# Reworked end of the expert value product: deferred last row blocks per output chunk, moved gathered-token merge, and epsilon folded into the RMS step

A Trainium2 kernel in Tile, reviewed for correctness before it was run.

## The reference

~~~python
import jax, jax.numpy as jnp
from jax import lax
import numpy as np
D_MODEL = 1024
BATCH = 1
SEQ = 256
DEPTH = 2
HEAD_DIM = 64
ROT_DIM = HEAD_DIM // 4
ROPE_THETA = 500000.0
NSA_HEADS = 8
NSA_KV_HEADS = 2
NSA_GROUP = NSA_HEADS // NSA_KV_HEADS
CMP_LEN = 32
CMP_STRIDE = 16
CMP_HID = 2 * HEAD_DIM
SLC_LEN = 64
SLC_TOPN = 16
WIN = 512
MOBA_HEADS = 8
MOBA_BLOCK = 256
MOBA_TOPK = 3
Q_CHUNK = 64
PEER_HEADS = 8
PEER_NKEYS = 128
PEER_EXPERTS = PEER_NKEYS * PEER_NKEYS
PEER_QDIM = 256
PEER_TOPK = 16
PEER_CHUNK = 128
RMS_EPS = 1e-6
NEG = -1e30
SEL_FORCE = 1e4
NSA_Q = NSA_HEADS * HEAD_DIM
NSA_KV = NSA_KV_HEADS * HEAD_DIM
MOBA_W = MOBA_HEADS * HEAD_DIM
IN_COLS = NSA_Q + 6 * NSA_KV + 3 * NSA_HEADS + 3 * MOBA_W + 2 * D_MODEL
kernel_name = "hybrid_nsa_moba_peer_adaln"
def rms_norm(x, g):
    xf = x.astype(jnp.float32)
    y = xf * lax.rsqrt(jnp.mean(xf * xf, axis=-1, keepdims=True) + RMS_EPS)
    return (y * g.astype(jnp.float32)).astype(x.dtype)
def partial_rope(x, pos):
    half = ROT_DIM // 2
    inv = ROPE_THETA ** (-jnp.arange(half, dtype=jnp.float32) / half)
    ang = pos.astype(jnp.float32)[:, None] * inv[None, :]
    cos = jnp.cos(ang)[None, :, None, :].astype(x.dtype)
    sin = jnp.sin(ang)[None, :, None, :].astype(x.dtype)
    x1, x2, rest = x[..., :half], x[..., half:ROT_DIM], x[..., ROT_DIM:]
    return jnp.concatenate([x1 * cos - x2 * sin, x2 * cos + x1 * sin, rest], axis=-1)
def masked_softmax(s, mask):
    s = jnp.where(mask, s.astype(jnp.float32), NEG)
    m = jnp.max(s, axis=-1, keepdims=True)
    p = jnp.where(mask, jnp.exp(s - m), 0.0)
    return p / jnp.maximum(jnp.sum(p, axis=-1, keepdims=True), 1e-30)
def split_cols(x, sizes):
    out, o = [], 0
    for n in sizes:
        out.append(x[..., o:o + n])
        o += n
    return out
def nsa_compress(k, pe, w1, w2):
    b, s = k.shape[:2]
    nc = (s - CMP_LEN) // CMP_STRIDE + 1
    idx = jnp.arange(nc)[:, None] * CMP_STRIDE + jnp.arange(CMP_LEN)[None, :]
    blk = k[:, idx] + pe[None, None, :, None, :]
    blk = jnp.transpose(blk, (0, 1, 3, 2, 4)).reshape(b, nc, NSA_KV_HEADS, CMP_LEN * HEAD_DIM)
    return jax.nn.gelu(blk @ w1) @ w2
def nsa_attention(q_rot, q_raw, kc, vc, ks, vs, kw, vw, gates):
    b, s = q_rot.shape[:2]
    nc = kc.shape[1]
    ns = s // SLC_LEN
    n_sel = min(SLC_TOPN, ns)
    scale = HEAD_DIM ** -0.5
    c_start = jnp.arange(nc) * CMP_STRIDE
    cmp_end = c_start + CMP_LEN - 1
    s_start = jnp.arange(ns) * SLC_LEN
    overlap = jnp.maximum(
        jnp.minimum(c_start[:, None] + CMP_LEN, s_start[None, :] + SLC_LEN)
        - jnp.maximum(c_start[:, None], s_start[None, :]), 0).astype(jnp.float32) / CMP_LEN
    ks_blk = ks.reshape(b, ns, SLC_LEN, NSA_KV_HEADS, HEAD_DIM).transpose(0, 3, 1, 2, 4)
    vs_blk = vs.reshape(b, ns, SLC_LEN, NSA_KV_HEADS, HEAD_DIM).transpose(0, 3, 1, 2, 4)
    kw_pad = jnp.pad(kw, ((0, 0), (WIN, 0), (0, 0), (0, 0)))
    vw_pad = jnp.pad(vw, ((0, 0), (WIN, 0), (0, 0), (0, 0)))
    bi = jnp.arange(b)[:, None, None, None]
    hi = jnp.arange(NSA_KV_HEADS)[None, :, None, None]
    blk_id = jnp.arange(ns)
    def chunk(i):
        s0 = i * Q_CHUNK
        t = s0 + jnp.arange(Q_CHUNK)
        qr = lax.dynamic_slice_in_dim(q_rot, s0, Q_CHUNK, 1).reshape(b, Q_CHUNK, NSA_KV_HEADS, NSA_GROUP, HEAD_DIM)
        qu = lax.dynamic_slice_in_dim(q_raw, s0, Q_CHUNK, 1).reshape(b, Q_CHUNK, NSA_KV_HEADS, NSA_GROUP, HEAD_DIM)
        g = lax.dynamic_slice_in_dim(gates, s0, Q_CHUNK, 1)
        sc = jnp.einsum('bqkgd,bckd->bkgqc', qu, kc).astype(jnp.float32) * scale
        p_c = masked_softmax(sc, cmp_end[None, :] <= t[:, None])
        o_c = jnp.einsum('bkgqc,bckd->bqkgd', p_c.astype(vc.dtype), vc)
        imp = jnp.einsum('bkgqc,cn->bkqn', p_c, overlap)
        cur = t // SLC_LEN
        valid = blk_id[None, :] <= cur[:, None]
        forced = (blk_id[None, :] == 0) | (blk_id[None, :] == cur[:, None]) | (blk_id[None, :] == cur[:, None] - 1)
        score = jnp.where(valid, jnp.where(forced, SEL_FORCE, imp), NEG)
        vals, idx = lax.top_k(score, n_sel)
        ok = vals > NEG * 0.5
        kg = ks_blk[bi, hi, idx]
        vg = vs_blk[bi, hi, idx]
        kpos = idx[..., None] * SLC_LEN + jnp.arange(SLC_LEN)
        smask = (ok[..., None] & (kpos <= t[None, None, :, None, None])).reshape(b, NSA_KV_HEADS, 1, Q_CHUNK, n_sel * SLC_LEN)
        ss = jnp.einsum('bqkgd,bkqnld->bkgqnl', qr, kg).reshape(b, NSA_KV_HEADS, NSA_GROUP, Q_CHUNK, n_sel * SLC_LEN)
        p_s = masked_softmax(ss.astype(jnp.float32) * scale, smask)
        p_s = p_s.reshape(b, NSA_KV_HEADS, NSA_GROUP, Q_CHUNK, n_sel, SLC_LEN).astype(vg.dtype)
        o_s = jnp.einsum('bkgqnl,bkqnld->bqkgd', p_s, vg)
        kwc = lax.dynamic_slice_in_dim(kw_pad, s0, WIN + Q_CHUNK, 1)
        vwc = lax.dynamic_slice_in_dim(vw_pad, s0, WIN + Q_CHUNK, 1)
        wpos = s0 - WIN + jnp.arange(WIN + Q_CHUNK)
        wmask = (wpos[None, :] <= t[:, None]) & (wpos[None, :] > t[:, None] - WIN) & (wpos[None, :] >= 0)
        sw = jnp.einsum('bqkgd,bjkd->bkgqj', qr, kwc).astype(jnp.float32) * scale
        p_w = masked_softmax(sw, wmask)
        o_w = jnp.einsum('bkgqj,bjkd->bqkgd', p_w.astype(vwc.dtype), vwc)
        shp = (b, Q_CHUNK, NSA_HEADS, HEAD_DIM)
        return (g[..., 0:1] * o_c.reshape(shp) + g[..., 1:2] * o_s.reshape(shp) + g[..., 2:3] * o_w.reshape(shp))
    out = lax.map(chunk, jnp.arange(s // Q_CHUNK))
    return jnp.transpose(out, (1, 0, 2, 3, 4)).reshape(b, s, NSA_Q)
def moba_attention(q, k, v):
    b, s = q.shape[:2]
    nb = -(-s // MOBA_BLOCK)
    pad = nb * MOBA_BLOCK - s
    n_top = min(MOBA_TOPK, nb)
    scale = HEAD_DIM ** -0.5
    k_pad = jnp.pad(k, ((0, 0), (0, pad), (0, 0), (0, 0)))
    v_pad = jnp.pad(v, ((0, 0), (0, pad), (0, 0), (0, 0)))
    k_blk = k_pad.reshape(b, nb, MOBA_BLOCK, MOBA_HEADS, HEAD_DIM).transpose(0, 3, 1, 2, 4)
    v_blk = v_pad.reshape(b, nb, MOBA_BLOCK, MOBA_HEADS, HEAD_DIM).transpose(0, 3, 1, 2, 4)
    k_mean = jnp.mean(k_blk.astype(jnp.float32), axis=3)
    bi = jnp.arange(b)[:, None, None, None]
    hi = jnp.arange(MOBA_HEADS)[None, :, None, None]
    def chunk(i):
        s0 = i * Q_CHUNK
        t = s0 + jnp.arange(Q_CHUNK)
        cur = s0 // MOBA_BLOCK
        qc = lax.dynamic_slice_in_dim(q, s0, Q_CHUNK, 1)
        gs = jnp.einsum('bqhd,bhnd->bhqn', qc.astype(jnp.float32), k_mean)
        gs = jnp.where(jnp.arange(nb) < cur, gs, NEG)
        vals, idx = lax.top_k(gs, n_top)
        ok = vals > NEG * 0.5
        kg = k_blk[bi, hi, idx]
        vg = v_blk[bi, hi, idx]
        s_sel = jnp.einsum('bqhd,bhqnld->bhqnl', qc, kg).reshape(b, MOBA_HEADS, Q_CHUNK, n_top * MOBA_BLOCK)
        m_sel = jnp.broadcast_to(ok[..., None], (b, MOBA_HEADS, Q_CHUNK, n_top, MOBA_BLOCK)).reshape(b, MOBA_HEADS, Q_CHUNK, n_top * MOBA_BLOCK)
        k_own = lax.dynamic_slice_in_dim(k_pad, cur * MOBA_BLOCK, MOBA_BLOCK, 1)
        v_own = lax.dynamic_slice_in_dim(v_pad, cur * MOBA_BLOCK, MOBA_BLOCK, 1)
        opos = cur * MOBA_BLOCK + jnp.arange(MOBA_BLOCK)
        s_own = jnp.einsum('bqhd,blhd->bhql', qc, k_own)
        m_own = jnp.broadcast_to(opos[None, :] <= t[:, None], (b, MOBA_HEADS, Q_CHUNK, MOBA_BLOCK))
        scores = jnp.concatenate([s_sel, s_own], axis=-1).astype(jnp.float32) * scale
        p = masked_softmax(scores, jnp.concatenate([m_sel, m_own], axis=-1)).astype(v.dtype)
        p_sel = p[..., :n_top * MOBA_BLOCK].reshape(b, MOBA_HEADS, Q_CHUNK, n_top, MOBA_BLOCK)
        p_own = p[..., n_top * MOBA_BLOCK:]
        return jnp.einsum('bhqnl,bhqnld->bqhd', p_sel, vg) + jnp.einsum('bhql,blhd->bqhd', p_own, v_own)
    out = lax.map(chunk, jnp.arange(s // Q_CHUNK))
    return jnp.transpose(out, (1, 0, 2, 3, 4)).reshape(b, s, MOBA_W)
def token_mixer(h, w_in, cmp_pe, cmp_w1, cmp_w2, w_up_nsa, w_up_moba, w_out):
    b, s, _ = h.shape
    pos = jnp.arange(s, dtype=jnp.int32)
    proj = h @ w_in
    sizes = (NSA_Q, NSA_KV, NSA_KV, NSA_KV, NSA_KV, NSA_KV, NSA_KV, 3 * NSA_HEADS,
             MOBA_W, MOBA_W, MOBA_W, D_MODEL, D_MODEL)
    nq, kc, vc, ks, vs, kw, vw, ng, mq, mk, mv, gn, gm = split_cols(proj, sizes)
    nq = nq.reshape(b, s, NSA_HEADS, HEAD_DIM)
    kvh = lambda z: z.reshape(b, s, NSA_KV_HEADS, HEAD_DIM)
    mh = lambda z: z.reshape(b, s, MOBA_HEADS, HEAD_DIM)
    kc = nsa_compress(kvh(kc), cmp_pe[0], cmp_w1[0], cmp_w2[0])
    vc = nsa_compress(kvh(vc), cmp_pe[1], cmp_w1[1], cmp_w2[1])
    nsa_gates = jax.nn.sigmoid(ng).reshape(b, s, NSA_HEADS, 3)
    o_nsa = nsa_attention(partial_rope(nq, pos), nq, kc, vc, partial_rope(kvh(ks), pos), kvh(vs),
                          partial_rope(kvh(kw), pos), kvh(vw), nsa_gates)
    o_moba = moba_attention(partial_rope(mh(mq), pos), partial_rope(mh(mk), pos), mh(mv))
    y = jax.nn.sigmoid(gn) * (o_nsa @ w_up_nsa) + jax.nn.sigmoid(gm) * (o_moba @ w_up_moba)
    return y @ w_out
def peer_ffn(h, wq, k1, k2, u, v):
    b, s, d = h.shape
    half = PEER_QDIM // 2
    tokens = h.reshape(-1, PEER_CHUNK, d)
    def chunk(ht):
        q = (ht @ wq).reshape(PEER_CHUNK, PEER_HEADS, 2, half)
        s1 = jnp.einsum('thd,nd->thn', q[:, :, 0], k1).astype(jnp.float32)
        s2 = jnp.einsum('thd,nd->thn', q[:, :, 1], k2).astype(jnp.float32)
        v1, i1 = lax.top_k(s1, PEER_TOPK)
        v2, i2 = lax.top_k(s2, PEER_TOPK)
        cand = (v1[..., :, None] + v2[..., None, :]).reshape(PEER_CHUNK, PEER_HEADS, PEER_TOPK * PEER_TOPK)
        vals, ci = lax.top_k(cand, PEER_TOPK)
        e = (jnp.take_along_axis(i1, ci // PEER_TOPK, axis=-1) * PEER_NKEYS
             + jnp.take_along_axis(i2, ci % PEER_TOPK, axis=-1))
        gate = jax.nn.softmax(vals, axis=-1).astype(ht.dtype)
        act = jax.nn.gelu(jnp.einsum('td,thkd->thk', ht, u[e]))
        return jnp.einsum('thk,thkd->td', gate * act, v[e])
    return lax.map(chunk, tokens).reshape(b, s, d)
def setup_inputs(seed: int = 0) -> dict:
    key = jax.random.key(seed)
    ks = jax.random.split(key, 20)
    nrm = lambda k, shape, sc: jax.random.normal(k, shape, jnp.float32) * sc
    D = D_MODEL
    return {
        "x": nrm(ks[0], (BATCH, SEQ, D), 1.0),
        "c": nrm(ks[1], (BATCH, D), 1.0),
        "w_ada": nrm(ks[2], (DEPTH, D, 6 * D), 0.5 * D ** -0.5),
        "b_ada": nrm(ks[3], (DEPTH, 6 * D), 0.02),
        "g_attn": 1.0 + nrm(ks[4], (DEPTH, D), 0.02),
        "g_ffn": 1.0 + nrm(ks[5], (DEPTH, D), 0.02),
        "w_in": nrm(ks[6], (DEPTH, D, IN_COLS), D ** -0.5),
        "cmp_pe": nrm(ks[7], (DEPTH, 2, CMP_LEN, HEAD_DIM), 0.1),
        "cmp_w1": nrm(ks[8], (DEPTH, 2, CMP_LEN * HEAD_DIM, CMP_HID), (CMP_LEN * HEAD_DIM) ** -0.5),
        "cmp_w2": nrm(ks[9], (DEPTH, 2, CMP_HID, HEAD_DIM), CMP_HID ** -0.5),
        "w_up_nsa": nrm(ks[10], (DEPTH, NSA_Q, D), NSA_Q ** -0.5),
        "w_up_moba": nrm(ks[11], (DEPTH, MOBA_W, D), MOBA_W ** -0.5),
        "w_out": nrm(ks[12], (DEPTH, D, D), D ** -0.5),
        "peer_wq": nrm(ks[13], (DEPTH, D, PEER_HEADS * PEER_QDIM), D ** -0.5),
        "peer_k1": nrm(ks[14], (DEPTH, PEER_NKEYS, PEER_QDIM // 2), (PEER_QDIM // 2) ** -0.5),
        "peer_k2": nrm(ks[15], (DEPTH, PEER_NKEYS, PEER_QDIM // 2), (PEER_QDIM // 2) ** -0.5),
        "peer_u": nrm(ks[16], (DEPTH, PEER_EXPERTS, D), D ** -0.5),
        "peer_v": nrm(ks[17], (DEPTH, PEER_EXPERTS, D), PEER_HEADS ** -0.5),
        "g_final": 1.0 + nrm(ks[18], (D,), 0.02),
    }
def reference(x, c, w_ada, b_ada, g_attn, g_ffn, w_in, cmp_pe, cmp_w1, cmp_w2, w_up_nsa, w_up_moba,
              w_out, peer_wq, peer_k1, peer_k2, peer_u, peer_v, g_final):
    sc_c = jax.nn.silu(c)
    for l in range(DEPTH):
        mod = sc_c @ w_ada[l] + b_ada[l]
        sh1, sc1, ga1, sh2, sc2, ga2 = jnp.split(mod, 6, axis=-1)
        h = rms_norm(x, g_attn[l]) * (1.0 + sc1[:, None, :]) + sh1[:, None, :]
        x = x + ga1[:, None, :] * token_mixer(h, w_in[l], cmp_pe[l], cmp_w1[l], cmp_w2[l],
                                              w_up_nsa[l], w_up_moba[l], w_out[l])
        h = rms_norm(x, g_ffn[l]) * (1.0 + sc2[:, None, :]) + sh2[:, None, :]
        x = x + ga2[:, None, :] * peer_ffn(h, peer_wq[l], peer_k1[l], peer_k2[l], peer_u[l], peer_v[l])
    return rms_norm(x, g_final)
_drawn_inputs = setup_inputs
def setup_inputs(seed=0):
    import zlib
    import numpy as np
    out = dict(_drawn_inputs(seed))
    spreads = {}
    factors = {'b_ada': 2.944, 'g_attn': 8.0, 'g_ffn': 4.499, 'cmp_pe': 6.523, 'g_final': 2.91}
    for name, (base, spread) in spreads.items():
        noise = np.random.default_rng([zlib.crc32(name.encode()), seed]).standard_normal(out[name].shape)
        drawn = base * np.exp(spread * noise) if base else spread * noise
        out[name] = __import__('jax').numpy.asarray(drawn.astype(out[name].dtype))
    for name, factor in factors.items():
        out[name] = (out[name] * factor).astype(out[name].dtype)
    return out
~~~

## The kernel before

This version passed the check below.

Parts that the change does not touch are left out, as marked.

~~~python
from itertools import chain
import numpy as np
import concourse.bacc as bacc
import concourse.bass as bass
import concourse.tile as tile
from concourse import mybir
from concourse.bass_utils import run_bass_kernel_spmd
F32 = mybir.dt.float32
F32R = mybir.dt.float32r
BF16 = mybir.dt.bfloat16
I32 = mybir.dt.int32
U32 = mybir.dt.uint32
AF = mybir.ActivationFunctionType
OP = mybir.AluOpType
AX = mybir.AxisListType
PSUM = bass.MemoryType.PSUM
D = 1024
SEQ = 256
DEPTH = 2
KC = 8
NT = 2
EPS = 1e-6
NEG = -1e30
SCALE = 0.125
NI = 128
PARTS = ((64, 2), (32, 4))
NG = sum(n for n, _ in PARTS)
ND = SEQ - NG
LOTS = NG
WIDE = 24576
NEXP = 128 * 128
W1 = 13
W2 = 8
UNIT = 1024
PIECES = 10
DEEP = 8
MD = 0
OD = 0
SD = (0, 1, 2)
QROW = 99
ROOMS = 14
AHEAD = QROW - (ROOMS * UNIT + ND - 1) // ND
F0 = 1
PAT = [(0, 2, 1), *[(1, 2, 1)] * 6]
FETCH_PACE = (0.8, 0.8)
SLACK = 1.5
BIAS = 1.2
T_Q = 2.7
T_U = 2.2
PLAN = "PDDD"
NOH = 4
ND_ = 3
NGB = 4
GE = 6
GP = 4
HAND = 9
CUTS = {NI - 6: 1, NI - 3: 2, NI - 2: 3}
V_PACE = (1.25, 8, 0.74)
BG = (1, 0.7)
N0 = 2
C01 = 0
C23 = 1
TH = 4
TL = 3
W4 = 4
CT = 2
SQ = 3
LATE = 0.3
U_W1 = 0
U_CMP = 4
U_KV = 8
U_NQ = 12
U_MQ = 16
U_MK = 20
U_MV = 24
U_GATE = 28
U_UP = 44
U_OUT = 52
U_WQ = 60
U_END = 76
C_ID, C_MASK, C_IOTA, C_COS, C_SIN, C_MC, C_M01, C_SELP, C_SELR, C_I50, C_STK, C_END = np.cumsum(
    [0, 128, 128, 128, 32, 32, 32, 32, 2, 8, 50, NG]).tolist()
V_C = 0
V_L = 8
V_LN = 48 + 8 + 8 + 32
V_GF = V_L + DEPTH * V_LN
V_END = V_GF + 8
S_W2K, S_W2V, S_K1, S_K2, S_NG, S_END = np.cumsum([0, 128, 64, 128, 128, 192]).tolist()
CAND_N = [16 // (a + 1) for a in range(8)]
CAND_OFF = np.cumsum([0] + CAND_N).tolist()
NCAND = CAND_OFF[-1] + 8
def ring_tiles():
    rooms = [*range(ROOMS), *[None] * DEEP]
    last, out = {}, {}
    for n in range(NI):
        while rooms and rooms[0] is not None and n > AHEAD + rooms[0] * UNIT // ND:
            rooms.pop(0)
        b = rooms.pop(0)
        rooms.append(b)
        if b is not None:
            out[n] = (b, last.get(b, -1))
            last[b] = n
    return out
class Build:
    def __init__(self, nc, tc, ctx, a, out):
        self.nc, self.tc, self.a, self.out = nc, tc, a, out
        pool = lambda name, bufs, **k: ctx.enter_context(tc.tile_pool(name=name, bufs=bufs, **k))
        self.cp = pool("const", 1)
        self.big = pool("big", 1)
        self.st = pool("stream", 1)
        self.wk = pool("work", 2)
        self.ps = pool("psum", 8, space=PSUM)
    def bank(self, dt=F32):
        return self.ps.tile([128, 512], dt, name="bank", tag="bank")
    def wide(self):
        return self.big.tile([128, WIDE], F32, name="wide", tag="wide", bufs=1)
    def side(self, dt):
        return self.big.tile([128, 8 * UNIT], dt, name="side", tag="side", bufs=1)
    def load_consts(self):
        nc, cp = self.nc, self.cp
        self.xT = cp.tile([128, KC, SEQ], F32, name="xT")
        self.vec = cp.tile([128, V_END], F32, name="vec")
        self.cst = cp.tile([128, C_END], F32, name="cst")
        self.mod = [cp.tile([128, 48], F32, name=f"mod{l}") for l in range(DEPTH)]
        self.small = [None] * DEPTH
        self.ones = cp.tile([128, 128], F32, name="ones")
        nc.gpsimd.memset(self.ones, 1.0)
        self.epst = cp.tile([128, 1], F32, name="epst")
        nc.gpsimd.memset(self.epst, EPS)
        self.epsd = cp.tile([1, 128], F32, name="epsd")
        nc.gpsimd.memset(self.epsd, EPS * D)
        self.bg = iter(())
        self.subs, self.put_off = [], False
        self.ss = None
        nc.sync.dma_start(self.vec, self.a["vec"])
        nc.sync.dma_start(self.cst, self.a["cst"])
        c = self.vec[:, V_C:V_C + 8]
        e = cp.tile([128, 8], F32, name="silu_e")
        nc.scalar.activation(e, c, AF.Exp, scale=-1.0)
        nc.vector.tensor_scalar(e, e, 1.0, None, op0=OP.add)
        nc.vector.reciprocal(e, e)
        self.sc = cp.tile([128, 8], F32, name="silu_c")
        nc.vector.tensor_mul(self.sc, c, e)
        self.load_sqrt()
        self.ident = self.cst[:, C_ID:C_ID + 128]
        self.iota = self.cst[:, C_IOTA:C_IOTA + 128]
        self.stack = self.cst[:, C_STK:C_STK + NG]
        nc.sync.dma_start(self.xT, self.a["xT"].rearrange("p (k t) -> p k t", k=KC))
        room = self.side(F32)
        self.begin = self.ada_steps(0, (1, 0), [room[:, i * UNIT:(i + 1) * UNIT] for i in range(8)], True)
        self.prepare(0)
        self.next[0](4, -1, most=0)
        next(self.begin)()
        self.S = self.layout_mixer(0)
        for s in self.silu_c():
            s()
        for k in range(KC):
            self.sum_sq(k)()
        for n in range(N0):
            next(self.begin)()
        self.rms_rstd()
        self.identb = cp.tile([128, 128], BF16, name="identb")
        nc.gpsimd.tensor_copy(self.identb, self.ident)
        self.iotab = cp.tile([1, 128], BF16, name="iotab")
        nc.gpsimd.tensor_copy(self.iotab, self.iota[0:1])
        w = 4 * ND_
        self.stepb = cp.tile([128, 128], BF16, name="stepb")
        nc.gpsimd.memset(self.stepb[:, :w], 0.0)
        nc.gpsimd.tensor_sub(self.stepb[:, w:], self.identb[:, w:], self.identb[:, :128 - w])
        self.onesb = cp.tile([1, 128], BF16, name="onesb")
        nc.gpsimd.memset(self.onesb, 1.0)
        self.maskb = cp.tile([128, 256], BF16, name="maskb")
        nc.gpsimd.memset(self.maskb[:, :128], 0.0)
        nc.gpsimd.tensor_copy(self.maskb[:, 128:], self.cst[:, C_MASK:C_MASK + 128])
    def first_norm(self):
        want = self.next[0]
        nc, m, v = self.nc, self.mod[0], self.vec[:, V_L:]
        def before(k, part):
# ... lines 179 to 185 left out
            elif part == 1:
                if 2 * k + 1 >= N0:
                    next(self.begin)()
                nc.vector.tensor_scalar(gs[:, k:k + 1], m[:, 8 + k:9 + k], v[:, 8 + k:9 + k], 1.0, op0=OP.add, op1=OP.add)
                nc.vector.tensor_add(m[:, k:k + 1], m[:, k:k + 1], v[:, k:k + 1])
                nc.vector.tensor_mul(gs[:, k:k + 1], gs[:, k:k + 1], v[:, 48 + k:49 + k])
        gs = self.wk.tile([128, 8], F32, name="gs", tag="gs")
        self.norm_mod(0, 0, before, gs)
        self.load_small(0)
    def silu_c(self):
        nc = self.nc
        ds = {}
        def diag(h):
            ds[h] = []
            for j in range(4):
                if j % 2 == 0:
                    x = self.wk.tile([128, SEQ], F32, name="diag", tag="t2", bufs=3)
                ds[h].append(x[:, j % 2 * 128:j % 2 * 128 + 128])
                nc.vector.tensor_scalar(ds[h][j], self.ident, self.sc[:, 4 * h + j:4 * h + j + 1], None, op0=OP.mult)
        def spread(h):
            p = self.bank()
            for j in range(4):
                nc.tensor.matmul(p[:, j * 128:(j + 1) * 128], self.ones, ds[h][j], start=True, stop=True)
            nc.scalar.activation(self.S["silu"][:, h * 512:(h + 1) * 512], p, AF.Copy)
        for h in range(2):
            yield lambda h=h: diag(h)
            yield lambda h=h: spread(h)
    def load_sqrt(self):
        t = self.wk.tile([128, 1], F32, name="early", tag="early")
        self.nc.scalar.activation(t, self.epst, AF.Abs_reciprocal_sqrt)
    def ada_steps(self, l, parts, bufs, mixed=False):
        nc = self.nc
        todo = [s * 8 + j for s in parts for j in range(8)]
        if mixed:
            todo = [s * 8 + j for j in range(8) for s in parts]
        buf = lambda n: bufs[n % len(bufs)]
        def load(n):
            if n < len(todo):
                nc.sync.dma_start(buf(n), self.a["w_ada"][l, todo[n]])
        def step(n):
            u = todo[n]
            nc.vector.scalar_tensor_tensor(buf(n), buf(n), 1.0, self.S["silu"], op0=OP.mult, op1=OP.mult,
                                           accum_out=self.mod[l][:, u:u + 1])
            load(n + len(bufs))
            if u % 8 == 7 and not mixed:
                b = V_L + l * V_LN
                m = self.mod[l][:, u - 7:u + 1]
                nc.vector.tensor_add(m, m, self.vec[:, b + u - 7:b + u + 1])
        def first():
            for n in range(len(bufs)):
                load(n)
        yield first
        for n in range(len(todo)):
            yield lambda n=n: step(n)
    def tick(self):
        self.due += self.bg_pace
        if self.due >= 1:
            self.due -= 1
            s = next(self.bg, None)
            if s is not None:
                s()
    def sum_sq(self, k, lo=0, hi=SEQ, sq=None):
        if sq is None:
            sq = self.wk.tile([128, SEQ], F32, name="sq", tag="t2", bufs=3)[:, :hi - lo]
        self.nc.scalar.activation(sq, self.xT[:, k, lo:hi], AF.Square)
        return lambda: self.sum_chunk(sq, lo, hi, k)
    def sum_chunk(self, sq, lo, hi, k):
        if self.ss is None:
            self.ss = self.bank()
            self.nc.tensor.matmul(self.ss[:, :SEQ], self.epsd, self.ones[0:1, 0:1].to_broadcast([1, SEQ]), start=True,
                                  stop=False, skip_group_check=True)
        self.nc.tensor.matmul(self.ss[:, lo:hi], self.ones, sq, start=False, stop=k == KC - 1, skip_group_check=True)
    def busy(self, n):
        p = self.bank()
        for _ in range(n):
            self.nc.tensor.matmul(p, self.identb, self.maskb[:, None, :].to_broadcast([128, 2, 256]), start=True,
                                  stop=True)
    def rms_rstd(self, fill=0):
        nc = self.nc
        p, self.ss = self.ss[:, :SEQ], None
        r = self.rstd = self.wk.tile([128, SEQ], F32, name="rstd", tag="rstd", bufs=1)
        q = self.wk.tile([128, SEQ], F32, name="rms", tag="t2", bufs=3)
        nc.scalar.activation(r, p, AF.Abs_reciprocal_sqrt, scale=1.0 / D)
        nc.vector.tensor_mul(q, r, r)
        nc.vector.scalar_tensor_tensor(q, q, -0.5 / D, p, op0=OP.mult, op1=OP.mult)
        nc.vector.scalar_tensor_tensor(r, q, 1.5, r, op0=OP.add, op1=OP.mult)
        self.busy(fill)
    def norm_scale(self, l, which):
        g = self.vec[:, V_L + l * V_LN + 48 + 8 * which:][:, :8]
        self.gs = self.wk.tile([128, 8], F32, name="gs", tag="gs")
        self.nc.vector.scalar_tensor_tensor(self.gs, self.mod[l][:, 24 * which + 8:24 * which + 16], 1.0, g, op0=OP.add,
                                            op1=OP.mult)
    def norm_mod(self, l, which, before=None, gs=None):
        nc = self.nc
        m = self.mod[l][:, 24 * which:24 * which + 24]
        if not before:
            gs = self.gs
        hHL = [self.st.tile([128, KC // 2, 2, SEQ], F32R, name="hHL", tag="h", bufs=2) for _ in range(2)]
        self.h = [hHL[k // 4][:, k % 4] for k in range(KC)]
        if which:
            self.norm_whole(gs, m)
            return
        hs = {}
        by_pool = range(KC) if before else ()
        for k in range(KC + 1):
            if k < KC:
                if before and not k:
                    before(0, 0)
                    before(0, 1)
                if before and k + 1 < KC:
                    before(k + 1, 0)
                h = hs[k] = self.wk.tile([128, SEQ], F32, name="h", tag="t2", bufs=3)
                nc.vector.scalar_tensor_tensor(h, self.xT[:, k], gs[:, k:k + 1], self.rstd, op0=OP.mult, op1=OP.mult)
                if before and k + 1 < KC:
                    before(k + 1, 1)
                nc.scalar.activation(self.h[k][:, 0], h, AF.Identity, bias=m[:, k:k + 1])
                if k in by_pool:
                    nc.scalar.activation(h, h, AF.Identity, bias=m[:, k:k + 1])
                    nc.gpsimd.tensor_sub(self.h[k][:, 1], h, self.h[k][:, 0].bitcast(F32))
            if k and k - 1 not in by_pool:
                nc.vector.scalar_tensor_tensor(self.h[k - 1][:, 1], hs.pop(k - 1), m[:, k - 1:k],
                                               self.h[k - 1][:, 0].bitcast(F32), op0=OP.add, op1=OP.subtract)
    def norm_whole(self, gs, m):
        nc = self.nc
        self.whole = self.st.tile([128, KC, SEQ], F32, name="whole", tag="whole", bufs=1)
        for k in range(KC + 1):
            if k < KC:
                h = self.wk.tile([128, SEQ], F32, name="h", tag="t2", bufs=3)
                nc.vector.scalar_tensor_tensor(h, self.xT[:, k], gs[:, k:k + 1], self.rstd, op0=OP.mult, op1=OP.mult)
                nc.scalar.activation(self.h[k][:, 0], h, AF.Identity, bias=m[:, k:k + 1])
                nc.scalar.activation(self.whole[:, k], h, AF.Identity, bias=m[:, k:k + 1])
            if k:
                nc.vector.tensor_sub(self.h[k - 1][:, 1], self.whole[:, k - 1], self.h[k - 1][:, 0].bitcast(F32))
    def piece(self, dt):
        return self.st.tile([128, UNIT], dt, name="piece", tag="piece", bufs=PIECES)
    def raw(self):
        return self.piece(F32)
    def feed(self, srcs, early, plain=(), elsewhere=(), vec_share=lambda i: i % 2):
# ... lines 324 to 328 left out
        def load(until, most):
            while nxt[0] < len(srcs) and (len(loaded) < most or nxt[0] <= until):
                i = nxt[0]
                nxt[0] += 1
                if i not in raws and i not in elsewhere:
                    raws[i] = self.raw()[:, :width[i]]
                    nc.sync.dma_start(raws[i], srcs[i])
                    loaded.add(i)
        def cut(i, pool):
            if i >= len(srcs) or i in Hs or i in plain:
# ... lines 339 to 341 left out
            nc.scalar.activation(Hs[i], raws[i], AF.Copy)
            eng = nc.gpsimd if pool or vec_share(i) else nc.vector
            self.subs.append(lambda: eng.tensor_sub(Ls[i], raws[i], Hs[i].bitcast(F32)))
            loaded.discard(i)
            if not self.put_off:
                self.flush()
        def want(i, ahead=2, pool=False, most=PIECES - 6):
            self.flush()
            loaded.difference_update([j for j in loaded if j < i])
            load(i + ahead, most)
            for j in range(i, i + ahead + 1):
                cut(j, pool)
                if j == i:
                    self.flush()
            return raws[i] if i in plain else (Hs.get(i), Ls.get(i))
        return want
    def flush(self):
        while self.subs:
            self.subs.pop(0)()
    def mm3(self, out, l, r, start, stop):
        mm = self.nc.tensor.matmul
        mm(out, l[0], r[0], start=start, stop=False, skip_group_check=True)
        mm(out, l[0], r[1], start=False, stop=False, skip_group_check=True)
        mm(out, l[1], r[0], start=False, stop=stop, skip_group_check=True)
    def proj_T(self, out, w, rhs=None, nk=KC, low_last=False):
        if low_last:
            for n, (a, b) in enumerate([(0, 0), (0, 1), (1, 0)]):
                for k in range(KC):
                    self.nc.tensor.matmul(out, w[a][:, k], self.h[k][:, b], start=n == 0 and k == 0,
                                          stop=n == 2 and k == KC - 1, skip_group_check=True)
            return
        for k in range(nk):
            r = (self.h[k][:, 0], self.h[k][:, 1]) if rhs is None else [x[:, k] for x in rhs]
            self.mm3(out, [x[:, k] for x in w], r, k == 0, k == nk - 1)
    def proj_many(self, outs, ws):
# ... lines 377 to 385 left out
    def rope(self, src, t, n):
# ... lines 387 to 389 left out
        A, B = self.S["rope"]()
        bc = lambda x: x[:, None, :].to_broadcast([128, n, x.shape[-1]])
        nc.vector.tensor_mul(A[:, :n], src[:, :, 0:16], bc(cos))
        nc.vector.tensor_mul(B[:, :n, 0:8], src[:, :, 8:16], bc(sin[:, 0:8]))
        nc.vector.tensor_mul(B[:, :n, 8:16], src[:, :, 0:8], bc(sin[:, 8:16]))
        return A, B
    def flip4(self, src):
        p = self.bank()
        for j in range(4):
            self.nc.tensor.transpose(p[:, j * 128:(j + 1) * 128], src[:, j * 128:(j + 1) * 128], self.ident)
        return p.rearrange("p (j t) -> p j t", j=4)
    def put4(self, dst, p):
        nc = self.nc
        if len(dst.shape) == 4:
            nc.scalar.activation(dst[:64, 0], p[:64], AF.Copy)
            nc.vector.tensor_copy(dst[64:, 1], p[64:])
        else:
            nc.scalar.activation(dst, p, AF.Copy)
    def layout_mixer(self, l):
        nc, S = self.nc, {}
# ... lines 410 to 430 left out
        S["B"] = take(sB, 1024).rearrange("p (a m g c) -> p a m g c", a=2, m=16, g=2)
        nc.gpsimd.memset(S["B"], 0.0)
        for x in (S["kT"], S["mkT"]):
            nc.gpsimd.memset(x[:64, 1], 0.0)
            nc.gpsimd.memset(x[64:, 0], 0.0)
        S["vM"] = v3(take(sB, 1024), 2)
        S["VBD"] = v3(take(sB, 512), 8)
# ... lines 438 to 444 left out
        P = [take(sW, 1536) for _ in range(2)]
# ... lines 446 to 452 left out
    def softmax(self, sc, gates):
        nc, wk = self.nc, self.wk
        s0, s1 = sc
        mx = wk.tile([128, 2, 4], F32, name="mx", tag="mx")
        sm = wk.tile([128, 2, 4], F32, name="sm", tag="sm")
# ... lines 458 to 463 left out
        P = self.S["P"]()
# ... lines 465 to 511 left out
    def values(self, hbs, tail=None):
        mm = lambda o, l, r, st, sp: self.nc.tensor.matmul(o, l, r, start=st, stop=sp, skip_group_check=True)
        PT = self.S["PT"]
# ... lines 515 to 523 left out
    def layer_stream(self, l):
        W = self.a["W"][l]
# ... lines 526 to 533 left out
    def token_mixer(self, l, want, pos):
        nc, wk = self.nc, self.wk
        S = self.S
# ... lines 537 to 614 left out
        cmx = wk.tile([128, NT, 8], F32, name="cmx", tag="cmx", bufs=1)
# ... lines 616 to 637 left out
        def ng_unit():
# ... lines 639 to 648 left out
            def put():
                g = wk.tile([128, 48], F32, name="gates", tag="gates", bufs=1)
# ... lines 651 to 676 left out
        def keys(ps):
            jobs = []
            for t in range(NT):
                kd = S["qk"]().rearrange("p (h e d) -> p h e d", h=4, e=2)
                src = ps[t][:, :256].rearrange("p (h d) -> p h d", h=4)
                A, B = self.rope(src, t, 4)
# ... lines 683 to 688 left out
        def heads(raw_dst, rot_dst):
            def done(ps):
                jobs = []
                for t in range(NT):
                    src = ps[t].rearrange("p (h d) -> p h d", h=8)
                    x = S["qk"]().rearrange("p (h d) -> p h d", h=8)
                    A, B = self.rope(src, t, 8)
# ... lines 696 to 805 left out
        ga = wk.tile([128, 8], F32, name="ga", tag="ga")
# ... lines 807 to 836 left out
        def out_put(j, p):
            def add():
                nc.vector.scalar_tensor_tensor(self.xT[:, j], p[:, :SEQ], ga[:, j:j + 1], self.xT[:, j],
                                               op0=OP.mult, op1=OP.add)
# ... lines 841 to 869 left out
    def topk_steps(self, l, qT, Q, t, halves):
# ... lines 871 to 904 left out
        def scores(n):
# ... lines 906 to 911 left out
            return p
        def build(tab, dst, a0, hs):
            for a in range(a0, a0 + 4):
                n = CAND_N[a]
# ... lines 916 to 939 left out
        def gate_norm():
            s = wk.tile([128, 8], F32, name="gsum", tag="gsum")
# ... lines 942 to 1006 left out
        INF = 1e9
# ... lines 1008 to 1109 left out
    def peer(self, l, want, pos, early, then):
        nc, wk = self.nc, self.wk
        G, flat = self.side(F32), self.wide()
        A = flat[:, :NI * ND].rearrange("p (i t) -> p i t", i=NI)
        Q = flat[:, QROW * ND:NI * ND]
        qT = flat[:, NI * ND:NI * ND + 4096].rearrange("p (j t) -> p j t", j=16)
        tab = wk.tile([128, 2 * ND + 128 + 3 * LOTS], F32, name="routes", tag="routes", bufs=1)
# ... lines 1117 to 1129 left out
        END = (0.0, None, None)
        def head(x):
            if x not in heads:
                heads[x] = next(x, None)
            return heads[x]
        def route(force=False):
            for r in routes:
                s = head(r)
                if s is not None:
# ... lines 1139 to 1145 left out
                    if not self.coded[1]:
                        return False
            return False
        def finish():
            while route(True):
                pass
            assert all(self.routed)
        def gather():
            s = head(gathers)
            if s is None or not s[0]():
                return False
            del heads[gathers]
            self.dve(1.2)
            s[1]()
            return True
        def fill(pace, most):
            if self.rows:
                credit[0] = min(credit[0] + pace, 3.0)
            while self.tv < self.now + most:
                if credit[0] > 0 and gather():
                    credit[0] -= 1
                elif not route():
                    break
        v = lambda x: x.rearrange("p (k n) -> p k n", k=KC)
        tiles = ring_tiles()
        ring = [flat[:, AHEAD * ND + n * UNIT:AHEAD * ND + (n + 1) * UNIT] for n in range(ROOMS)]
        u0 = pos["u"]
        last = []
        for j in range(16):
            self.now += T_Q
            w = [v(x) for x in want(pos[U_WQ + j], 1 if j == 1 else 2)]
            p = self.bank()
            if j == 0:
                two = (p, w)
            elif j == 1:
                self.proj_many([two[0][:, :SEQ], p[:, :SEQ]], [two[1], w])
                last.append(lambda p=two[0]: nc.scalar.activation(qT[:, 0], p[:, :SEQ], AF.Copy))
                self.q_done = -1
            else:
                self.proj_T(p[:, :SEQ], w, low_last=j == 2)
            while last:
                last.pop()()
                self.q_done += 1
            if j:
                last.append(lambda p=p, j=j: nc.scalar.activation(qT[:, j], p[:, :SEQ], AF.Copy))
            for n in range(j * ROOMS // 16, (j + 1) * ROOMS // 16):
                early[u0 + n] = ring[n]
                nc.sync.dma_start(ring[n], self.a["uT"][l, n])
            fill(FETCH_PACE[0], SLACK)
        last.pop()()
        self.q_done = 16
        more = [self.st.tile([128, 2, UNIT], F32, name="rows", tag="h", bufs=2) for _ in range(2)]
        gathers = self.gather_steps(l, G, [more[n // 2][:, n % 2] for n in range(4)])
        head(gathers)
        self.pump()
        dst = lambda i: A[:, i]
        ps = {}
        def differences(tb):
# ... lines 1204 to 1206 left out
            if fresh:
                nc.tensor.matmul(v, self.onesb, self.iotab[:, None, :].to_broadcast([1, 4, 128]), start=True, stop=False,
                                 skip_group_check=True)
            sel = (self.identb if fresh else self.stepb)[:, t % 128:t % 128 + 4, None]
            nc.tensor.matmul(v, self.low[:, t // 128], sel.to_broadcast([128, 4, 128]), start=False, stop=True,
                             skip_group_check=True)
        def begin(tb):
            if tb >= nb:
# ... lines 1215 to 1217 left out
        def one_hots(tb, more=True):
            o1, o2 = ohs[tb % NOH][:, 0:4], ohs[tb % NOH][:, 4:8].rearrange("p a n -> p (a n)")
            if more:
                begin(tb + 1)
            nc.scalar.activation(o2, o2, AF.Relu, bias=1.0, scale=-1.0)
            for j in range(4):
                t = tb * 4 + j
                first, gate = self.slots[:, 0, t:t + 1], self.slots[:, 1, t:t + 1]
                eng = nc.gpsimd if PLAN[j] == "P" else nc.vector
                eng.tensor_scalar(o1[:, j], self.iota, first, gate, op0=OP.is_equal, op1=OP.mult)
            return o1, ohs[tb % NOH][:, 4:8]
        def spread_gates(tb):
            o1, o2 = oh.pop(0)
            p = gates[tb % NGB].rearrange("p (i t) -> p i t", t=4)
            for j in range(4):
                nc.tensor.matmul(p[:, :, j], o2[:, j], o1[:, j], start=True, stop=True, skip_group_check=True)
            return p
        nb = ND // 4
        for i in range(NI + 1):
            if i == NI - 1:
                diffs = [self.bank() for _ in range(ND_)]
                for n in range(ND_):
                    differences(n)
            if i == NI:
                ohs = [self.piece(F32).rearrange("p (a n) -> p a n", a=8) for _ in range(NOH)]
                gates = [self.bank() for _ in range(NGB)]
                begin(0)
                begin(1)
                oh = [one_hots(n, False) for n in range(2)]
            if i:
                nc.scalar.activation(dst(i - 1), ps.pop(i - 1)[:, :ND], AF.Gelu_apprx_tanh)
            if i < NI:
                self.now += T_U
                if i == QROW:
                    finish()
                w = v(want(u0 + i, most=DEEP))
                for n, (b, after) in tiles.items():
                    if after >= 0 and after + 1 == i:
                        early[u0 + n] = ring[b]
                        nc.sync.dma_start(ring[b], self.a["uT"][l, n])
                p = ps[i] = self.bank()
                for k in range(KC):
                    nc.tensor.matmul(p[:, :ND], w[:, k], self.whole[:, k, :ND], start=(k == 0), stop=(k == KC - 1))
                fill(FETCH_PACE[0], SLACK)
                if i == NI - 1:
                    while self.weighed < 2 and gather():
                        pass
                    head(gathers)
                    self.pump()
            else:
                first = spread_gates(0)
        vsrc = [self.a["v"][(l * NI + i) * 128:(l * NI + i + 1) * 128] for i in range(NI)]
        ahead = {}
        spare = self.whole.rearrange("p k t -> p (k t)")
        seen = wk.tile([128, 1], F32, name="seen", tag="seen", bufs=1)
        want = self.feed(vsrc, ahead, range(NI))
        begin(2)
        differences(3)
        for tb in range(nb):
            n = tb + NOH - 2
            if n < nb:
                oh.append(one_hots(n))
            if n + 2 < nb:
                differences(n + 2)
            if tb == 2:
                want(0, -1, most=PIECES - NOH)
                for n in range(4):
                    i = PIECES - NOH + n
                    ahead[i] = flat[:, NI * ND + n * UNIT:NI * ND + (n + 1) * UNIT]
                    nc.sync.dma_start(ahead[i], vsrc[i])
                for n in range(2):
                    i = PIECES - NOH + 4 + n
                    ahead[i] = spare[:, n * UNIT:(n + 1) * UNIT]
                    nc.sync.dma_start(ahead[i], vsrc[i])
                self.pump()
            p = spread_gates(tb) if tb else first
            w = A[:, :, tb * 4:tb * 4 + 4]
            nc.vector.tensor_tensor(out=w, in0=w, in1=p, op=OP.mult)
        banks = [self.bank() for _ in range(4)]
        acc = [banks[k // 2][:, (k % 2) * SEQ:(k % 2) * SEQ + ND] for k in range(KC)]
        gate = self.mod[l][:, 40:48]
        squares = G[:, :KC * NG].rearrange("p (k t) -> p k t", k=KC)
        def add(k, lo, hi, x):
            nc.vector.scalar_tensor_tensor(self.xT[:, k, lo:hi], x, gate[:, k:k + 1], self.xT[:, k, lo:hi], op0=OP.mult,
                                           op1=OP.add)
        def gathered_part():
            at, col = SEQ, 0
            for a, (n, _) in enumerate(PARTS):
                p = self.bank()
                at -= n
                for k in range(KC):
                    nc.tensor.matmul(p[:, k * n:(k + 1) * n], self.gacc[a][:, k * 128:(k + 1) * 128],
                                     self.stack[:, col:col + n], start=True, stop=True, skip_group_check=True)
                for k in range(KC):
                    add(k, at, at + n, p[:, k * n:(k + 1) * n])
                col += n
            nc.scalar.activation(squares, self.xT[:, :, ND:], AF.Square)
        for i in range(NI):
            if i == NI - HAND:
                then([*[flat[:, NI * ND + n * UNIT:][:, :UNIT] for n in range(4)],
                      *[spare[:, n * UNIT:(n + 1) * UNIT] for n in range(2)]])
            if l + 1 < DEPTH and i in CUTS:
                self.next[0](0, CUTS[i], most=0)
            r = want(i, most=DEEP if i < NI - 8 else 4)
            for k in range(KC):
                nc.tensor.matmul(acc[k], r[:, k * 128:(k + 1) * 128], dst(i), start=i == 0 and k % 2 == 0, stop=i == NI - 1,
                                 skip_group_check=True)
            credit[0] = min(credit[0] + V_PACE[0 if i < V_PACE[1] else 2], 2.0)
            if credit[0] > 0 and head(gathers) is not None and V_PACE[1] <= i < NI - 9:
                nc.vector.tensor_copy(seen, ahead[max(ahead)][:, 0:1])
            while credit[0] > 0 and gather():
                credit[0] -= 1
            if i == NI - GE:
                while gather():
                    pass
            if i == NI - GP:
                gathered_part()
            if i == NI - 2:
                for k in range(KC):
                    self.sum_chunk(squares[:, k], ND, SEQ, k)
            if i == NI - SQ:
                self.load_sqrt()
        sums = []
        for k in range(KC):
            add(k, 0, ND, acc[k])
            sums.append(self.sum_sq(k, 0, ND, G[:, UNIT + k * ND:UNIT + (k + 1) * ND]))
            if k:
                sums.pop(0)()
        while sums:
            sums.pop(0)()
        if l + 1 < DEPTH:
            self.S = self.layout_mixer(l + 1)
        if l + 1 < DEPTH:
            self.norm_scale(l + 1, 0)
        self.rms_rstd(W2)
    def final(self):
        nc = self.nc
        y = self.side(F32)[:, :2048].rearrange("p (k t) -> p k t", k=KC)
        for k in range(KC):
            nc.vector.scalar_tensor_tensor(y[:, k], self.xT[:, k], self.vec[:, V_GF + k:V_GF + k + 1], self.rstd,
                                           op0=OP.mult, op1=OP.mult)
            if k % 2:
                nc.sync.dma_start(self.out[:, (k - 1) * SEQ:(k + 1) * SEQ], y[:, k - 1:k + 1].rearrange("p k t -> p (k t)"))
    def run(self):
        with self.tc.manual_schedule():
            self.load_consts()
            for l in range(DEPTH):
                self.layer(l)
            self.final()
    def prepare(self, l, rooms=()):
        if l == DEPTH:
            return
        self.small[l] = self.wk.tile([128, S_NG], F32, name="small", tag="small", bufs=1)
        self.tv = self.tp = self.now = 0.0
        self.next = self.layer_stream(l)
        for n, r in enumerate(rooms):
            self.next[2][n] = r[:, :self.next[3][n].shape[-1]]
            self.nc.sync.dma_start(self.next[2][n], self.next[3][n])
        if l:
            self.load_small(l)
    def load_small(self, l):
        self.nc.sync.dma_start(self.small[l], self.a["small"][l, :, :S_NG])
    def layer(self, l):
# ... lines 1381 to 1388 left out
        if l:
            self.norm_mod(l, 0)
        else:
            self.first_norm()
        self.token_mixer(l, want, pos)
        self.put_off = True
        want(pos[U_WQ])
        self.put_off = False
        self.norm_mod(l, 1)
        self.flush()
# ... lines 1399 to 1423 left out
def layout(x, c, w_ada, b_ada, g_attn, g_ffn, w_in, cmp_pe, cmp_w1, cmp_w2, w_up_nsa, w_up_moba, w_out, peer_wq,
# ... lines 1425 to 1427 left out
    for l in range(DEPTH):
        vec += [col(b_ada[l]), col(g_attn[l]), col(g_ffn[l])]
        vec += [cmp_pe[l, kv].reshape(16, 128).T for kv in range(2)]
    vec.append(col(g_final))
    chunkT = lambda w: w.reshape(-1, 128, w.shape[1] // 128, 128).transpose(2, 1, 0, 3).reshape(w.shape[1] // 128, 128, -1)
    units, small = [], []
    for l in range(DEPTH):
# ... lines 1435 to 1441 left out
        u += [tok(np.concatenate([ks, kw, vs, vw], 1)), tok(nq), tok(mq), tok(mk), tok(mv)]
        u.append(chunkT(np.concatenate([gn, gm], 1)))
        up = np.concatenate([chunkT(w_up_nsa[l]), chunkT(w_up_moba[l])], 2)
        u += [up, chunkT(w_out[l]), chunkT(peer_wq[l])]
        units.append(np.concatenate(u, 0))
        small.append(np.concatenate([cmp_w2[l, 0], cmp_w2[l, 0], cmp_w2[l, 1], peer_k1[l].T, peer_k2[l].T,
                                     ng.reshape(8, 128, 24).transpose(1, 0, 2).reshape(128, 192)], 1))
    uT = peer_u.reshape(DEPTH, NI, 128, KC, 128).transpose(0, 1, 4, 3, 2).reshape(DEPTH, NI, 128, D)
    xT = x[0].T.reshape(KC, 128, SEQ).transpose(1, 0, 2).reshape(128, KC * SEQ)
    rows = lambda z: z.reshape(DEPTH * NEXP, D)
# ... lines 1452 to 1454 left out
def kernel(x, c, w_ada, b_ada, g_attn, g_ffn, w_in, cmp_pe, cmp_w1, cmp_w2, w_up_nsa, w_up_moba, w_out, peer_wq,
           peer_k1, peer_k2, peer_u, peer_v, g_final):
    from contextlib import ExitStack
    arrs = layout(*[np.asarray(z) for z in (x, c, w_ada, b_ada, g_attn, g_ffn, w_in, cmp_pe, cmp_w1, cmp_w2, w_up_nsa,
                                            w_up_moba, w_out, peer_wq, peer_k1, peer_k2, peer_u, peer_v, g_final)])
    nc = bacc.Bacc("TRN2", target_bir_lowering=False, num_devices=1, dynamic_dma_scratch_size=8192)
    aps = {k: nc.dram_tensor(f"in_{k}_dram", v.shape, mybir.dt.from_np(v.dtype), kind="ExternalInput").ap()
           for k, v in arrs.items()}
    out = nc.dram_tensor("out_0_dram", (128, KC * SEQ), F32, kind="ExternalOutput").ap()
# ... lines 1464 to 1469 left out
~~~

## The change

The last `TAIL` row blocks of the V product are held back and multiplied chunk by chunk. The residual add, the square and the sum of squares of one chunk can then overlap the matmuls of the next. The gathered tokens' merge and their sums of squares move into that chunk loop, at the points named by `GP`. Epsilon no longer enters through a one-row matmul into the sum bank: it is the bias of the reciprocal square root and a term of the Newton step, and an unused filler bank is no longer requested.

~~~diff
--- before.py
+++ after.py
@@ -51,9 +51,10 @@
 NOH = 4
 ND_ = 3
 NGB = 4
 GE = 6
-GP = 4
+TAIL = 4
+GP = (1, 4)
 HAND = 9
 CUTS = {NI - 6: 1, NI - 3: 2, NI - 2: 3}
 V_PACE = (1.25, 8, 0.74)
 BG = (1, 0.7)
@@ -126,10 +127,8 @@
         self.ones = cp.tile([128, 128], F32, name="ones")
         nc.gpsimd.memset(self.ones, 1.0)
         self.epst = cp.tile([128, 1], F32, name="epst")
         nc.gpsimd.memset(self.epst, EPS)
-        self.epsd = cp.tile([1, 128], F32, name="epsd")
-        nc.gpsimd.memset(self.epsd, EPS * D)
         self.bg = iter(())
         self.subs, self.put_off = [], False
         self.ss = None
         nc.sync.dma_start(self.vec, self.a["vec"])
@@ -250,12 +249,12 @@
         self.nc.scalar.activation(sq, self.xT[:, k, lo:hi], AF.Square)
         return lambda: self.sum_chunk(sq, lo, hi, k)
     def sum_chunk(self, sq, lo, hi, k):
         if self.ss is None:
-            self.ss = self.bank()
-            self.nc.tensor.matmul(self.ss[:, :SEQ], self.epsd, self.ones[0:1, 0:1].to_broadcast([1, SEQ]), start=True,
-                                  stop=False, skip_group_check=True)
-        self.nc.tensor.matmul(self.ss[:, lo:hi], self.ones, sq, start=False, stop=k == KC - 1, skip_group_check=True)
+            self.ss, start = self.bank(), True
+        else:
+            start = False
+        self.nc.tensor.matmul(self.ss[:, lo:hi], self.ones, sq, start=start, stop=k == KC - 1, skip_group_check=True)
     def busy(self, n):
         p = self.bank()
         for _ in range(n):
             self.nc.tensor.matmul(p, self.identb, self.maskb[:, None, :].to_broadcast([128, 2, 256]), start=True,
@@ -264,13 +263,14 @@
         nc = self.nc
         p, self.ss = self.ss[:, :SEQ], None
         r = self.rstd = self.wk.tile([128, SEQ], F32, name="rstd", tag="rstd", bufs=1)
         q = self.wk.tile([128, SEQ], F32, name="rms", tag="t2", bufs=3)
-        nc.scalar.activation(r, p, AF.Abs_reciprocal_sqrt, scale=1.0 / D)
-        nc.vector.tensor_mul(q, r, r)
-        nc.vector.scalar_tensor_tensor(q, q, -0.5 / D, p, op0=OP.mult, op1=OP.mult)
+        nc.scalar.activation(r, p, AF.Abs_reciprocal_sqrt, bias=self.epst, scale=1.0 / D)
+        nc.vector.scalar_tensor_tensor(q, r, -0.5 / D, r, op0=OP.mult, op1=OP.mult)
+        nc.vector.scalar_tensor_tensor(q, p, EPS * D, q, op0=OP.add, op1=OP.mult)
         nc.vector.scalar_tensor_tensor(r, q, 1.5, r, op0=OP.add, op1=OP.mult)
-        self.busy(fill)
+        if fill:
+            self.busy(fill)
     def norm_scale(self, l, which):
         g = self.vec[:, V_L + l * V_LN + 48 + 8 * which:][:, :8]
         self.gs = self.wk.tile([128, 8], F32, name="gs", tag="gs")
         self.nc.vector.scalar_tensor_tensor(self.gs, self.mod[l][:, 24 * which + 8:24 * which + 16], 1.0, g, op0=OP.add,
@@ -1311,39 +1311,45 @@
                 for k in range(KC):
                     add(k, at, at + n, p[:, k * n:(k + 1) * n])
                 col += n
             nc.scalar.activation(squares, self.xT[:, :, ND:], AF.Square)
+        def product(k, i, r):
+            nc.tensor.matmul(acc[k], r[:, k * 128:(k + 1) * 128], dst(i), start=i == 0 and k % 2 == 0, stop=i == NI - 1,
+                             skip_group_check=True)
+        tail = []
         for i in range(NI):
             if i == NI - HAND:
                 then([*[flat[:, NI * ND + n * UNIT:][:, :UNIT] for n in range(4)],
                       *[spare[:, n * UNIT:(n + 1) * UNIT] for n in range(2)]])
             if l + 1 < DEPTH and i in CUTS:
                 self.next[0](0, CUTS[i], most=0)
             r = want(i, most=DEEP if i < NI - 8 else 4)
-            for k in range(KC):
-                nc.tensor.matmul(acc[k], r[:, k * 128:(k + 1) * 128], dst(i), start=i == 0 and k % 2 == 0, stop=i == NI - 1,
-                                 skip_group_check=True)
+            tail.append((i, r))
+            for k in range(KC if i < NI - TAIL else 0):
+                product(k, *tail.pop() if k == KC - 1 else tail[-1])
             credit[0] = min(credit[0] + V_PACE[0 if i < V_PACE[1] else 2], 2.0)
             if credit[0] > 0 and head(gathers) is not None and V_PACE[1] <= i < NI - 9:
                 nc.vector.tensor_copy(seen, ahead[max(ahead)][:, 0:1])
             while credit[0] > 0 and gather():
                 credit[0] -= 1
             if i == NI - GE:
                 while gather():
                     pass
-            if i == NI - GP:
-                gathered_part()
-            if i == NI - 2:
-                for k in range(KC):
-                    self.sum_chunk(squares[:, k], ND, SEQ, k)
             if i == NI - SQ:
                 self.load_sqrt()
         sums = []
         for k in range(KC):
+            for i, r in tail:
+                product(k, i, r)
             add(k, 0, ND, acc[k])
             sums.append(self.sum_sq(k, 0, ND, G[:, UNIT + k * ND:UNIT + (k + 1) * ND]))
             if k:
                 sums.pop(0)()
+            if k == GP[0]:
+                gathered_part()
+            if k == GP[1]:
+                for j in range(KC):
+                    self.sum_chunk(squares[:, j], ND, SEQ, j)
         while sums:
             sums.pop(0)()
         if l + 1 < DEPTH:
             self.S = self.layout_mixer(l + 1)
~~~

## The check

The check is the build for the chip, then a run in the instruction-level simulator with its race detector on. The run must end, and the outputs must be finite and agree with the reference within bounds. The ways it can end:

A. it passes
B. a data race: two accesses to the same memory (SBUF, PSUM or DRAM) that nothing orders, a PSUM bank conflict among them
C. a semaphore race: a wait that different increments can meet, or an increment or clear that is not ordered with a wait and can change what the wait sees
D. deadlock or hang: instructions wait on each other for ever, whether the build finds the cycle, the simulator stops, or the run times out
E. NaN or inf turns up in an output or on the way
F. wrong values: finite, but they differ from the reference by more than the check allows
G. a read of memory that was never written or still holds another tile's data, or an access out of bounds
H. the build refuses the kernel: no space, an operand or instruction that the hardware rules do not allow, or a check of the builder such as low-precision accumulation
I. the chip stops the program with an error

## The review, before the run

**1. Slots of tag "piece" (`PIECES = 10`), least trusted.** The old loop finished with row block i inside trip i. Now `tail.append((i, r))` keeps blocks 124 to 127 until `for i, r in tail: product(k, i, r)`, whose last reads come at k = 7, after the loop. `CUTS` is unchanged: the next layer's units are still cut at trips 122, 125 and 126.

V blocks in flight:
- At trip 119, `most=DEEP` leaves 119..126 loaded.
- From trip 120, `most` is 4, so nothing loads until trip 124, which loads 127.
- Only blocks 6..11 live in `ahead` rooms, so 124..127 are all pieces.

Cost of a cut: the body that allocates `Hs[i]` and `Ls[i]` is not shown. The default `most=PIECES - 6` with `ahead=2` fits three units of two pieces each. The first four raw units sit in `flat`, and all four are cut before `layout_mixer(l + 1)`, which fits L being a piece of its own rather than an in-place overwrite.

| trip | H/L pieces after cut | V live, before | total | V live, after | total |
|---|---|---|---|---|---|
| 122 | 4 | 122..126 = 5 | 9 | 5 | 9 |
| 125 | 6 | 125..127 = 3 | 9 | 124..127 = 4 | 10 |
| 126 | 8 | 126, 127 = 2 | 10 | 124..127 = 4 | **12** |

The old schedule fits exactly. The new one asks for two slots that do not exist when `self.next[0](0, CUTS[i], most=0)` runs at trip 126 in layer 0.

Can the wait resolve? The copy `nc.scalar.activation(Hs[i], raws[i], AF.Copy)` for unit 3 needs a slot. The other six H/L pieces have their last reads in the next layer. The four V pieces are released by the k = 7 products on PE.

PE reaches those only after `sums.pop(0)()` at k = 1, whose matmul reads the square made by `sum_sq` on ScalarE. That activation is written after the blocked copy. With `manual_schedule()` keeping written order, ScalarE waits for PE and PE waits for ScalarE. An in-place L could avoid this.

**2. Scratch in G.** `sum_sq` for k = 0 and 1 now writes `G[:, UNIT:UNIT + 320]` before `gathered_part()` reads `self.gacc`. Previously the merge came first. If a `gacc` buffer lies in the second unit of G, those columns become squares and the result is finite but wrong. `gather_steps` is hidden and SBUF is tight, so this stays open. It could only show if the kernel builds.

**3. PSUM.** The tail uses four `acc` banks, one `ss`, two in `gathered_part` and one in `busy`: eight, as many as the pool has. Two chunks share a bank, so `add(0)` and `product(1, …)` touch one bank; Tile serialises them, which costs only time.

**4. Written bits of `ss`.** The first `sum_chunk` has start=True on columns 0:160 and clears the bits of the whole bank, as the Trainium skill's "PSUM — Partial Sum Buffer" page states. The first write to 160:256 without start therefore overwrites and later ones add. `acc[1]` already relies on this. No second start follows in the bank.

**5. Accumulation of `acc`.** Each chunk still receives i = 0..127 once, in order. start falls on i = 0 of the even chunk and stop on i = 127. `*tail.pop() if k == KC - 1 else tail[-1]` parses as intended and empties the list before trip 124.

**6. RMS numerics.** q = −0.5·r²/D, then (p + EPS·D)·q, then (q + 1.5)·r is the Newton step for p/D + eps. `epst` is a [128, 1] fp32 bias. Each instruction has at most one PSUM input. Safe.

**7. Other order.** Gathers end at trip 122 (`GE = 6`), before any of this. Squares occupy G columns 0..767 and sums 1024..2303, disjoint and in bounds. The last layer skips the cuts, so only layer 0 meets the shortage.

Chances: A 18%, B 2%, C 1%, D 64%, E 1%, F 9%, G 2%, H 3%, I 0%.
Forecast: D

## The result

The version deadlocked.

~~~text
DeadlockException: Deadlock detected!
Tile wide_7890 (needed by I-7891, InstMemset from kernel.py::432) is waiting for a slot of tag 'wide' (without tag= or offset=, a tile's tag is its name) of pool 'big' (bufs=1); all of that tag's slots are held by wide_2692.
Tile piece_7786 (needed by I-7788, InstActivation from kernel.py::342) is waiting for a slot of tag 'piece' (without tag= or offset=, a tile's tag is its name) of pool 'stream' (bufs=10); all of that tag's slots are held by piece_7694, piece_7706, piece_7724, piece_7753, piece_7754, piece_7757, piece_7758, piece_7778, piece_7780, piece_7781.
If the tiles on a line above must be live at the same time, raise bufs= for their tag or give some of them another tag.
  line 1470, in kernel: with tile.TileContext(nc) as tc, ExitStack() as ctx:
~~~

## The repair

A later version passed the same check. Against the failing version:

~~~diff
--- before.py
+++ after.py
@@ -46,19 +46,19 @@
 SLACK = 1.5
 BIAS = 1.2
 T_Q = 2.7
 T_U = 2.2
 PLAN = "PDDD"
 NOH = 4
 ND_ = 3
 NGB = 4
 GE = 6
-TAIL = 4
+TAIL = 2
 GP = (1, 4)
 HAND = 9
 CUTS = {NI - 6: 1, NI - 3: 2, NI - 2: 3}
 V_PACE = (1.25, 8, 0.74)
 BG = (1, 0.7)
 N0 = 2
 C01 = 0
 C23 = 1
 TH = 4
~~~

## Why

**The lines.** The value loop now keeps its last blocks: `tail.append((i, r))` with `for k in range(KC if i < NI - TAIL else 0)` and `TAIL = 4`. The products of blocks 124 to 127 move to `product(k, i, r)` after the loop, and each block's last read is at k = 7. `CUTS = {NI - 6: 1, NI - 3: 2, NI - 2: 3}` still cuts the next layer's units into the same `piece` tag at trips 122, 125 and 126. That happens only in layer 0, because of `if l + 1 < DEPTH`.

**The count.**
- Trip 122 calls `want(0, 1)`, which cuts units 0 and 1: four pieces.
- Trip 124 loads block 127.
- Trip 125 cuts unit 2: six pieces. With blocks 124 to 127 that makes ten.
- Trip 126 cuts unit 3 and needs an eleventh piece for H and a twelfth for L. `PIECES` is 10.

**The message fits this.** Line 342 is `nc.scalar.activation(Hs[i], raws[i], AF.Copy)`, counted from the omission marks; the hunks above it cancel. The ten holders, in number order, are three singles, the adjacent pairs 7753/7754 and 7757/7758, the single 7778, and the pair 7780/7781.

The three pairs read as H and L of units 0, 1 and 2. The single 7778, between the second and third cut, reads as block 127. The first three singles read as blocks 124 to 126.

After 7781 come a copy and a subtraction (7782, 7783), then the tile and activation of `load_sqrt()` at trip 125 (7784, 7785). Then come 7786, 7787 and I-7788, the fourth unit's copy at trip 126. This mapping is inferred from spacing; the tool names no trip.

**The order.** The holders are all written before I-7788 in the code. The four block pieces are released by tail products written after it. The six H and L pieces have their last reads in the next layer.

On ScalarE, the square in `sum_sq` for chunk 0 is written after I-7788. At k = 1, `sums.pop(0)()` puts a matmul that reads this square on TensorE, ahead of the products for k = 2 to 7. So ScalarE waits at I-7788 for pieces that TensorE frees only after work that waits for ScalarE. This assumes that `manual_schedule()` keeps written order; its code is not shown.

**The `wide` line is a consequence.** Line 432 is `nc.gpsimd.memset(S["B"], 0.0)` in `layout_mixer(l + 1)`, written after the loop. The earlier tile wide_2692 fits `flat`, which the tail products read through `dst(i)`. The fourth unit's raw data appears to lie there too, through the rooms given to `then`. Neither the tail products nor I-7788 finishes, so the slot stays held.

**The repair.** `TAIL = 2` is its only line. Blocks 124 and 125 finish inside their own trips. At trip 125 the demand is 3 + 6 = 9. At trip 126 it is 2 + 8 = 10, the same totals as the version before the change. The wait can then be met by instructions written earlier, so this is a cure and not a silenced check. By the same count, `TAIL = 3` would need 11 at trip 126 (not run).

**What had nothing to do with it.** The repair leaves the epsilon bias, the new Newton form, the `start` handling in `sum_chunk`, `if fill`, and `GP = (1, 4)` as they were, and the result passed. Those parts neither caused the deadlock nor broke the check's bounds with `TAIL = 2`.

**Not settled.** The body of `cut` is partly left out, so H and L as separate pieces rests on the holder list. Whether `TAIL = 4` with more pieces would build and pass was not run.

## On a chip

The build stopped, so no program reached a chip, and the slots are the builder's bookkeeping rather than hardware. If those waits were emitted as they stand, ScalarE and TensorE would wait on each other; the Trainium skill's "Debugging Trainium Hangs" page lists an unsatisfiable set of semaphore waits as a cause of hangs. No chip run is shown.

## The review in hindsight

The review chose the right letter, and its first section named the cause. The deciding step was the table of pieces per trip, which set the unchanged `CUTS` against the longer life of blocks 124 to 127: 10 after trip 125, 12 at trip 126. The tool's list bears this out with ten holders and a waiting copy from line 342. The review then traced the cycle from the blocked copy through the chunk-0 square and the k = 1 sum matmul to the k = 7 products.

It rested on an inference about hidden lines, that H and L take a piece each, and on `manual_schedule()` keeping written order. It argued the first from `most=PIECES - 6` and from the raw units in `flat` all being cut before `layout_mixer(l + 1)`; the adjacent holder numbers agree.

It did not mention the second waiting tile, `wide`. The call `self.S = self.layout_mixer(l + 1)` after the products, together with `def wide(self)` and its `bufs=1`, would have suggested that this slot is stuck behind the same products, though the line of `layout_mixer` that takes it is left out. That omission did not affect the forecast.

The doubt about squares overwriting `gacc` in `G` did not come true: the repaired version keeps `GP = (1, 4)` and passed.

## What to carry to other kernels

When a change postpones the last read of a tile, recount every tag it shares, trip by trip, together with prefetches or next-phase allocations that the change left alone. If the old schedule already filled the tag exactly, holding even a few tiles for longer can be enough to deadlock. Then check whether the instruction that frees a slot is written after the one that waits for it, and whether the freeing engine depends on later work of the waiting engine. When a deadlock message lists several tiles, look for the one whose wait keeps the others' slots held.
